# A change to a kernel

A Trainium2 kernel in Tile. Each change is traced through the code before it is run; then its result is given, and at the end why.

## The inputs

From the reference program:

~~~python
D_MODEL = 1024
BATCH = 1
SEQ = 256
DEPTH = 2
N_A = DEPTH // 2
N_B = DEPTH - N_A
N_DENSE = (DEPTH + 1) // 2
N_MOE = DEPTH // 2
CONV_WIDTH = 3
HEAD_DIM = 64
N_HEADS = D_MODEL // (2 * HEAD_DIM)
V_DIM = 2 * HEAD_DIM
D_FF = 256 * ((8 * D_MODEL // 3 + 255) // 256)
N_EXPERTS = 8
TOP_K = 2
D_FF_EXPERT = 7 * D_MODEL // 2
Q_BLOCK = 128
EPS = 1e-6
kernel_name = "yoco_shortconv_diffattn_moe"
_drawn_inputs = setup_inputs
def setup_inputs(seed: int = 0) -> dict:
    key = jax.random.key(seed)
    ks = jax.random.split(key, 24)
    D = D_MODEL
    f32 = jnp.float32
    def nrm(k, shape, scale):
        return jax.random.normal(k, shape, f32) * scale
    def gain(k, shape):
        return 1.0 + 0.02 * jax.random.normal(k, shape, f32)
    kv_width = 2 * N_HEADS * HEAD_DIM + N_HEADS * V_DIM
    return {
        "x": jax.random.normal(ks[0], (BATCH, SEQ, D), f32),
        "ln_mix": gain(ks[1], (DEPTH, D)),
        "ln_ffn": gain(ks[2], (DEPTH, D)),
        "conv_w_in": nrm(ks[3], (N_A, D, 3 * D), D ** -0.5),
        "conv_w": nrm(ks[4], (N_A, CONV_WIDTH, D), CONV_WIDTH ** -0.5),
        "conv_w_out": nrm(ks[5], (N_A, D, D), D ** -0.5),
        "ln_kv": gain(ks[6], (D,)),
        "w_kv": nrm(ks[7], (D, kv_width), D ** -0.5),
        "k_norm": gain(ks[8], (HEAD_DIM,)),
        "attn_w_q": nrm(ks[9], (N_B, D, 2 * N_HEADS * HEAD_DIM), D ** -0.5),
        "q_norm": gain(ks[10], (N_B, HEAD_DIM)),
        "lam_params": nrm(ks[11], (N_B, 4, HEAD_DIM), 0.1),
        "sub_norm": gain(ks[12], (N_B, V_DIM)),
        "attn_w_o": nrm(ks[13], (N_B, N_HEADS * V_DIM, D), (N_HEADS * V_DIM) ** -0.5),
        "ffn_w_gu": nrm(ks[14], (N_DENSE, D, 2 * D_FF), D ** -0.5),
        "ffn_w_down": nrm(ks[15], (N_DENSE, D_FF, D), D_FF ** -0.5),
        "router_w": nrm(ks[16], (N_MOE, D, N_EXPERTS), D ** -0.5),
        "moe_w_gu": nrm(ks[17], (N_MOE, N_EXPERTS, D, 2 * D_FF_EXPERT), D ** -0.5),
        "moe_w_down": nrm(ks[18], (N_MOE, N_EXPERTS, D_FF_EXPERT, D), D_FF_EXPERT ** -0.5),
    }
def setup_inputs(seed=0):
    import zlib
    import numpy as np
    out = dict(_drawn_inputs(seed))
    spreads = {}
    factors = {'ln_kv': 2.851, 'k_norm': 4.676, 'q_norm': 2.86, 'sub_norm': 3.72}
    for name, (base, spread) in spreads.items():
        noise = np.random.default_rng([zlib.crc32(name.encode()), seed]).standard_normal(out[name].shape)
        drawn = base * np.exp(spread * noise) if base else spread * noise
        out[name] = __import__('jax').numpy.asarray(drawn.astype(out[name].dtype))
    for name, factor in factors.items():
        out[name] = (out[name] * factor).astype(out[name].dtype)
    return out
~~~

## The kernel

This version passes the check below. Parts that the changes do not touch are left out, as marked.

~~~python
import math
from contextlib import ExitStack
from functools import partial
import concourse.bass as bass
import concourse.tile as tile
from concourse import mybir
from concourse._compat import with_exitstack
from concourse.masks import make_identity
F32 = mybir.dt.float32
F32R = mybir.dt.float32r
I32 = mybir.dt.int32
AF = mybir.ActivationFunctionType
# ... lines 13 to 15 left out
P = 128
EPS = 1e-6
NEG = -1e30
CUTS = [(0, 512), (512, 512)]
SPLIT, RAW, ROOMS, PAIRS = 4, 5, 7, 5
ORDER = "BBYYYXXXBBXXBYYSSSSXH"
WARM, N_WARM = 14, (0, 2, 2, 4)
GROUP, GROUPS, AT_ONCE = 32, 3, 2
SLOTS = GROUP * GROUPS
TURNS = [0, 5, 1, 2, 6, 3, 4, 7]
LIGHT = 5
CONV = [6, 7, 10, 13]
# ... lines 28 to 40 left out
def trunk(ctx: ExitStack, tc: tile.TileContext, x, ln_mix, ln_ffn, conv_w_in, conv_w, conv_w_out,
# ... lines 42 to 45 left out
    KD = D // P
    NT = x.shape[1] // P
    NE = moe_w_gu.shape[1]
    FE = moe_w_down.shape[2]
    F = ffn_w_down.shape[1]
    PE, ACT, DVE = mybir.EngineType.PE, mybir.EngineType.Activation, mybir.EngineType.DVE
    LAM_INIT = 0.8 - 0.6 * math.exp(-0.3)
    assert NT == 2 and KD == 8
    const = ctx.enter_context(tc.tile_pool(name="const", bufs=1))
    small = ctx.enter_context(tc.tile_pool(name="small", bufs=4))
    psum = ctx.enter_context(tc.tile_pool(name="psum", bufs=4, space=PSUM))
    split = ctx.enter_context(tc.tile_pool(name="split", bufs=SPLIT))
    rawp = ctx.enter_context(tc.tile_pool(name="raw", bufs=RAW))
    hTp = ctx.enter_context(tc.tile_pool(name="hT", bufs=3))
    pairs = ctx.enter_context(tc.tile_pool(name="pairs", bufs=PAIRS))
    rooms = ctx.enter_context(tc.tile_pool(name="rooms", bufs=ROOMS))
    n_ = [0]
    def nm(s):
        n_[0] += 1
        return f"{s}_{n_[0]}"
    def room(*dims, dt=F32, pool=rooms):
        t = pool.tile([P, 2048], F32, tag="raw", name=nm("room"))
        t = t.bitcast(dt) if dt is not F32 else t
        names = "abc"[:len(dims)]
        spec = f"p ({' '.join(names)}) -> p {' '.join(names)}"
        return t[:, :math.prod(dims)].rearrange(spec, **dict(zip(names, dims)))
# ... lines 72 to 84 left out
        for part in src:
# ... lines 86 to 151 left out
    def rows(acc, aT, w, first, last, outer="all", f0=0, at=(), cuts=CUTS):
# ... lines 153 to 189 left out
    ident = const.tile([P, P], F32, tag="ident", name="ident")
    make_identity(nc, ident)
    mhalf = const.tile([P, 16], F32, tag="mhalf", name="mhalf")
# ... lines 193 to 201 left out
    for _ in range(WARM):
# ... lines 203 to 236 left out
    def new_T():
        t = room(2, KD, P, dt=F32R, pool=hTp)
        return t[:, 0], t[:, 1]
    def untransposed(t):
        return t.rearrange("p k n -> p (k n)")
# ... lines 242 to 246 left out
    class Norm:
        def __init__(self):
            self.hT, self.r = {}, {}
        def half(self, t, b, acc=None):
# ... lines 251 to 255 left out
            for k in range(4):
                nc.tensor.transpose(pt[:, k], xs[t][:, (4 * b + k) * P:(4 * b + k + 1) * P], ident)
# ... lines 258 to 261 left out
        def turn(self, t, b, acc=None):
            def run():
                with tc.high_priority():
                    self.half(t, b, acc)
            return run
# ... lines 267 to 271 left out
    N = Norm()
# ... lines 273 to 278 left out
    bT, uT = room(KD, NT * P), room(KD, NT * P)
    z_ = [room(2, KD, P, dt=F32R) for _ in range(NT)]
    zT = [(z[:, 0], z[:, 1]) for z in z_]
    bc_, uz_ = room(2, NT, 512), room(2, NT, 512)
    def in_tile(c0, at=(), v=None):
        ps = [bank("A") for _ in range(NT)]
        cols(ps, N.of, halves(load(col_src(w, c0, 512)) if v is None else v, g_mix0), "t", at)
        return ps
    def to_T(src, dst):
        pt = bank3()
        for k in range(4):
            nc.tensor.transpose(pt[:, k], src[:, k * P:(k + 1) * P], ident)
# ... lines 291 to 293 left out
    def conv(h, t, u):
        def run():
            to_T(u[t], uT[:, 4 * h:4 * h + 4, t * P:(t + 1) * P])
            z = uz_[:, 1, t].rearrange("p (j n) -> p j n", n=P)
            for j in range(4):
                k = 4 * h + j
                nc.scalar.activation(z[:, j], uT[:, k, t * P:(t + 1) * P], AF.Copy, scale=cw[2][:, k:k + 1])
                for i in range(2):
                    c0 = 0 if t else 2 - i
                    nc.vector.scalar_tensor_tensor(z[:, j, c0:], uT[:, k, t * P - 2 + i + c0:(t + 1) * P - 2 + i],
                                                   cw[i][:, k:k + 1], z[:, j, c0:], op0=ALU.mult, op1=ALU.add)
# ... lines 305 to 312 left out
    at = [(CONV[0], N.turn(1, 0)), (CONV[1], N.turn(1, 1)), (CONV[2], N.rms(0)), (CONV[3], N.rms(1))]
    for h in range(2):
        b = scaled(in_tile(h * 512, at, None if h else w_in0), 0)
# ... lines 316 to 323 left out
        for t in range(NT):
            ut = uz_[:, 0, t]
            nc.vector.scalar_tensor_tensor(ut, pv[t], N.r[t], c[t], op0=ALU.mult, op1=ALU.mult)
            u.append(ut)
        at = [(3, conv(h, 0, u)), (6, conv(h, 1, u))]
    late_consts()
    acc = accs()
    rows(acc, zT, halves(load(row_src(conv_w_out[0], 0, 512))), True, False, "hh", 0,
         at=[(2, conv(1, 0, u)), (4, conv(1, 1, u))])
    N = Norm()
    rows(acc, zT, halves(load(row_src(conv_w_out[0], 512, 512))), False, True, "hh", 4,
         at=[(10, N.turn(0, 0, acc)), (12, N.turn(0, 1, acc))])
    def glu_T(a, n, ah, al):
        m = n // P
        pt = bank3()
        for k in range(m):
            nc.tensor.transpose(pt[:, k], a[:, k * P:(k + 1) * P], ident)
# ... lines 341 to 343 left out
    misc = room(2, 1024)
    act_ = room(4, 512)
    aT_ = [room(2, 2, 512, dt=F32R) for _ in range(2)]
    groups = [(f, min(512, F - f)) for f in range(0, F, 512)]
    groups.insert(1, groups.pop())
    pend = None
    for gi, (f, n) in enumerate(groups):
        pg = [bank() for _ in range(NT)]
        v = halves(load(col_src(ffn_w_gu[0], f, n)), g_ffn0)
        if gi == 0:
            cols(pg, N.of, v, "t", [(1, N.turn(1, 0, acc)), (3, N.turn(1, 1, acc)), (8, N.rms(0)),
# ... lines 355 to 359 left out
        for t in range(NT):
            a = act_[:, 2 * (gi % 2) + t]
            nc.scalar.activation(a[:, :n], pg[t][:, :n], AF.Silu, scale=N.r[t])
            act.append(a)
        pu = [bank() for _ in range(NT)]
# ... lines 365 to 369 left out
        def turn_act(n=n, act=act, aT=aT, gi=gi):
            for t in range(NT):
                aT.append(glu_T(act[t], n, aT_[gi % 2][:, t, 0], aT_[gi % 2][:, t, 1]))
        if pend:
            rows(acc, pend[0], halves(load(row_src(ffn_w_down[0], pend[1], pend[2]))), gi == 1, False,
                 at=[(4, turn_act)])
# ... lines 376 to 379 left out
    rows(acc, pend[0], halves(load(row_src(ffn_w_down[0], pend[1], pend[2]))), False, True, "hh",
         at=[(10, N2.turn(0, 0, acc)), (12, N2.turn(0, 1, acc))])
    N = N2
    places[:] = [[in_split] * 4]
    local = ctx.enter_context(tc.tile_pool(name="local", bufs=2, reuse_waits="tile"))
    misc = room(2, 1024)
    heads = [room(2, 4, NT * P, dt=F32R) for _ in range(3)]
    weights = [None, room(4, 2, NT * P)]
    probs = [None, room(2, 8, P, dt=F32R)]
    values = [room(4, 512, dt=F32R, pool=pairs) for _ in range(2)]
    weights[0] = misc[:, 1].rearrange("p (h c n) -> p h c n", h=4, c=2)
    probs[0] = room(2, 4, P, dt=F32R)
    sq_ = [0]
    mask = local.tile([P, 512], F32, tag="ah", name="mask", bufs=1)[:, :2 * P]
    nc.gpsimd.memset(mask, 0.0)
    nc.gpsimd.affine_select(mask[:, P:], mask[:, P:], pattern=[[-1, P]], compare_op=ALU.is_ge,
                            fill=NEG, base=0, channel_multiplier=1)
    class Normed:
        def __init__(self, ps, groups, width, pre):
            self.ps, self.groups, self.width = ps, groups, width
# ... lines 400 to 402 left out
            ss = small.tile([P, 8], F32, tag="gss", name=nm("gss"))[:, :groups]
            nc.vector.tensor_reduce(ss, sq.rearrange("p (g w) -> p g w", w=width), axis=AX.X, op=ALU.add)
            self.r = rstd_of(ss, groups, 1.0 / width, pre)
        def scale(self):
            g, w = self.groups, self.width
            self.kn = local.tile([P, 512], F32, tag="act", name=nm("kn"), bufs=3)
            nc.vector.tensor_tensor(self.kn.rearrange("p (g w) -> p g w", w=w),
                                    self.ps.rearrange("p (g w) -> p g w", w=w),
                                    self.r[:, :, None].to_broadcast([P, g, w]), op=ALU.mult)
        def turn(self, g, hi, lo):
            pt = bank3()
            for k in range(4):
                nc.tensor.transpose(pt[:, k], self.kn[:, k * P:(k + 1) * P], ident)
            evac_by(hi, lo, pt, g)
    class Heads:
        def __init__(self, ps, g, room):
            self.ps, self.g, self.n = ps, g, {}
            self.h, self.l = room[:, 0], room[:, 1]
        def norm(self, t):
            def run():
                self.n[t] = Normed(self.ps[t], 8, 64, N.r[t].to_broadcast([P, 8]))
# ... lines 424 to 426 left out
        def turn(self, t):
            s = slice(t * P, (t + 1) * P)
            return lambda: self.n[t].turn(self.g, self.h[:, :, s], self.l[:, :, s])
    def value(ps, t, room):
        return lambda: evac_by(room[:, 2 * t], room[:, 2 * t + 1], ps[t], N.r[t])
    class Softmax:
# ... lines 433 to 436 left out
        def scores(self, h0, n):
            q, k, nk = self.q, self.k, self.nk
            qs = slice(self.t * P, (self.t + 1) * P)
            def run():
                ps = [bank(), bank()]
                for h in range(h0, h0 + n):
                    for c in range(2):
                        d = slice(c * 64, c * 64 + 64)
                        mm3(ps[c][:, (h - h0) * nk:(h - h0 + 1) * nk], q.h[d, h, qs], q.l[d, h, qs],
                            k.h[d, h, :nk], k.l[d, h, :nk], True, True)
                for h in range(h0, h0 + n):
                    for c in range(2):
                        s = weights[self.t][:, h, c]
                        nc.vector.tensor_tensor_reduce(
                            out=s, in0=ps[c][:, (h - h0) * nk:(h - h0 + 1) * nk], in1=mask[:, 2 * P - nk:],
                            scale=1.0, scalar=-3.0e38, op0=ALU.add, op1=ALU.max,
# ... lines 453 to 470 left out
        def combine(self):
# ... lines 472 to 475 left out
            nc.gpsimd.tensor_tensor(p0, p0, p1, op=ALU.add)
        def turn(self):
            n = self.t + 1
            self.ph, self.pl = probs[self.t][:, 0], probs[self.t][:, 1]
            for b in range(n):
                pt = bank3()
                for j in range(4):
                    h, kb = divmod(4 * b + j, n)
                    nc.tensor.transpose(pt[:, j], self.sm[h, 0][:, kb * P:(kb + 1) * P], ident)
                evac(self.ph[:, 4 * b:4 * b + 4], self.pl[:, 4 * b:4 * b + 4], pt)
    mixed = {}
    def mix(sm, v, i):
        def run():
            n = sm.t + 1
            po = bank()
            for h in range(4):
                s = slice(h * P, (h + 1) * P)
# ... lines 493 to 500 left out
    def out_T(i, t):
        return lambda: mixed[i, t].turn(g_o, oT[t][0][:, 4 * i:4 * i + 4], oT[t][1][:, 4 * i:4 * i + 4])
# ... lines 503 to 505 left out
    ps_ = [[bank("A") for _ in range(NT)] for _ in src]
# ... lines 507 to 511 left out
    oT = [new_T() for _ in range(NT)]
    def part(i, j, f):
        return lambda: w_[i][j][f]()
    events = (
        N.turn(1, 0, acc), N.turn(1, 1, acc), N.rms(0), N.rms(1),
        k0.norm(0), k0.norm(1), k0.scale(0), k0.turn(0), k0.scale(1), k0.turn(1),
        q0.norm(0), q0.norm(1), q0.scale(0), q0.turn(0), q0.scale(1), q0.turn(1),
        s00.scores(0, 4), s00.join, s00.combine, s01.scores(0, 2), s01.scores(2, 2), s01.join, s01.combine,
        s00.turn, s01.turn,
        k1.norm(0), k1.norm(1), k1.scale(0), k1.turn(0), k1.scale(1), k1.turn(1),
        q1.norm(0), q1.norm(1), q1.scale(0), q1.turn(0), q1.scale(1), q1.turn(1),
        s10.scores(0, 4), s10.join, s10.combine, s11.scores(0, 2), s11.scores(2, 2), s11.join, s11.combine,
        s10.turn, s11.turn,
# ... lines 525 to 527 left out
        *(part(i, j, f) for i in range(1, 8) for j in range(4) for f in (1, 2)))
    events = list(zip(ATTENTION, events))
    def at(i):
        n = {8: 16, 10: 16}.get(i, 1)
        return [((math.floor(p) - 16 * i) // n, f) for p, f in sorted(events, key=lambda e: e[0])
                if 16 * i <= p < 16 * i + 16]
    def of_(i):
        return [p for q in w_[i] for p in q[0]]
    chunks = [(f, min(2048, FE - f)) for f in range(0, FE, 2048)]
    ring, ahead = [0], []
    def new_room():
        i = ORDER[ring[0] % len(ORDER)]
        ring[0] += 1
        return room(2048, pool={"X": rooms, "Y": pairs, "B": rawp, "S": split, "H": hTp}[i])
    def by_rows(t):
        return t.rearrange("p (i n) -> p i n", i=2)
    def gate_up_rooms(w, f, n, up):
        src = w.rearrange("(k p) (two n) -> two k p n", p=P, two=2)[up][:, :, f:f + n]
        return [[(slice(0, n), src[k])] for k in range(KD)]
    def down_rooms(w, f, n, apart=False):
        how = "(r p i) n -> r p i n" if n == 2048 else "(r i p) n -> r p i n"
        src = w[f:f + n].rearrange(how, p=P, i=2)
        if apart:
            return [[(slice(i * D, i * D + D), src[r][:, i]) for i in range(2)] for r in range(n // 256)]
        return [[(None, src[r])] for r in range(n // 256)]
    def load_room(parts):
        r = new_room()
        for c, src in parts:
            nc.sync.dma_start(by_rows(r) if c is None else r[:, c], src)
        return r
    def in_order(experts_, last=False):
        late_ = []
        for j, (gu, down) in enumerate(experts_):
            for f, n in chunks:
                m = len(late_) // 2
                yield from gate_up_rooms(gu, f, n, 0)
                yield from late_[:m]
                yield from gate_up_rooms(gu, f, n, 1)
                yield from late_[m:]
                late_ = down_rooms(down, f, n, last and j == NE - 1 and f + n == FE)
        yield from late_
    numbers = {}
    def weights_of(e):
# ... lines 571 to 584 stand in the diff
    info = [small.tile([P, 2], F32, tag=f"info{t}", name=f"info{t}", bufs=1) for t in range(NT)]
    for t in range(NT):
        nc.gpsimd.iota(info[t][:, :1], pattern=[[1, 1]], base=t * P + 1, channel_multiplier=1,
                       allow_small_or_imprecise_dtypes=True)
    dram = ctx.enter_context(tc.tile_pool(name="dram", bufs=1, space=bass.MemoryType.DRAM))
# ... lines 590 to 599 stand in the diff
                            base=-1, channel_multiplier=0)
    hh = [untransposed(i) for i in new_T()]
# ... lines 602 to 607 stand in the diff
        def __init__(self, t):
            self.t, self.xg = t, {}
            self.hf = hf[t].rearrange("p (k n) -> p k n", n=P)
            self.ss = small.tile([P, 2], F32, tag="ss2", name=nm("ss"))
        def residual(self, b):
            residual(acc2, self.t, b)
            if b:
                nc.sync.dma_start(before[self.t * P:self.t * P + P], xs[self.t])
        def gain(self, b):
            s = slice(b * 512, b * 512 + 512)
            self.xg[b] = local.tile([P, 512], F32, tag="act", name=nm("xg"), bufs=3)
            nc.vector.tensor_mul(self.xg[b], xs[self.t][:, s], g_row[b])
        def high(self, b):
            s = slice(b * 512, b * 512 + 512)
            nc.scalar.activation(hh[self.t][:, s], self.xg[b], AF.Copy)
        def low(self, b):
            s = slice(b * 512, b * 512 + 512)
            nc.vector.tensor_sub(hl[self.t][:, s], self.xg[b], hh[self.t][:, s].bitcast(F32))
        def turn(self, b):
            self.pt = bank3()
            for k in range(4):
                nc.tensor.transpose(self.pt[:, k], xs[self.t][:, (4 * b + k) * P:(4 * b + k + 1) * P], ident)
        def turned(self, b):
            nc.scalar.activation(self.hf[:, 4 * b:4 * b + 4], self.pt, AF.Copy)
        def rms(self):
# ... lines 633 to 635 left out
            nc.gpsimd.tensor_tensor(self.ss[:, 0:1], self.ss[:, 0:1], self.ss[:, 1:2], op=ALU.add)
# ... lines 637 to 643 left out
        def choose(self):
            self.lg = pl = small.tile([P, NE], F32, tag="lg", name=nm("lg"))
            nc.vector.tensor_copy(pl, self.pl[:, :NE])
            other = pl[:, None, :].to_broadcast([P, NE, NE])
            own = pl[:, :, None].to_broadcast([P, NE, NE])
# ... lines 649 to 651 left out
            nc.vector.tensor_tensor(eq, other, own, op=ALU.is_equal)
# ... lines 653 to 655 left out
            nc.vector.tensor_reduce(rank, gt, axis=AX.X, op=ALU.add)
            self.sel = local.tile([P, NE], F32, tag=f"sel{self.t}", name=nm("sel"), bufs=1)
            nc.vector.tensor_scalar(self.sel, rank, 2.0, None, op0=ALU.is_lt)
        def place(self):
            pp = bank()
            for t in range(self.t + 1):
                nc.tensor.matmul(pp[:, :NE], tri if t == self.t else ones, way[t].sel, start=t == 0, stop=t == self.t)
            self.pp = pp
# ... lines 664 to 669 stand in the diff
            nc.vector.tensor_reduce(mx, self.lg, axis=AX.X, op=ALU.max, negate=True)
            self.e = small.tile([P, NE], F32, tag="e", name=nm("e"))
            nc.scalar.activation(self.e, self.lg, AF.Exp, bias=mx)
        def gated(self):
            e = self.e
            nc.vector.tensor_mul(e, e, self.sel)
            es = small.tile([P, 1], F32, tag="es", name=nm("es"))
# ... lines 677 to 683 stand in the diff
            self.oh, self.ps = [], {}
            self.xe = xe_[0]
            xe_.append(xe_.pop(0))
        def one_hot(self, t):
            o = local.tile([P, P], F32R, tag="oh", name=nm("oh"))
            nc.vector.tensor_scalar(o, iota[:, :P], self.pos[t], None, op0=ALU.is_equal)
            self.oh.append(o)
        def products(self, b, t):
# ... lines 692 to 694 left out
                self.ps[b] = ps[:, :n * SLOTS].rearrange("p (j s) -> p j s", s=SLOTS)
            for j in range(n):
                for i, part in enumerate((hh[t], hl[t])):
                    nc.tensor.matmul(self.ps[b][:, j], part[:, (b + j) * P:(b + j + 1) * P], self.oh[t][:, :SLOTS],
                                     start=t + i + j == 0, stop=t == NT - 1 and i == 1 and j == n - 1)
        def out(self, b):
            if b // self.n % 2:
# ... lines 702 to 712 stand in the diff
            self.own = small.tile([P, 1], F32, tag="own", name=nm("own"))
            nc.vector.tensor_copy(self.own, pb[:, n:n + 1])
            nc.scalar.activation(self.way, pb[:, :NT * P], AF.Copy)
        def factors(self, pb):
            for g in range(GROUPS):
                nc.tensor.matmul(pb[:, g:g + 1], every[:, g], self.own, start=True, stop=True)
            self.r = small.tile([P, GROUPS], F32, tag="re", name=nm("re"))
            nc.vector.tensor_copy(self.r, pb[:, :GROUPS])
    class Fetch:
        r = None
        def __init__(self, pos, groups):
            self.pos, self.groups = pos, groups
            self.xe = xe_[0]
            xe_.append(xe_.pop(0))
        def one_hot(self):
            self.oh = []
            for t in range(NT):
                o = local.tile([P, P], F32, tag="oh", name=nm("oh"))
                nc.vector.tensor_scalar(o, iota[:, :P], self.pos[t], None, op0=ALU.is_equal)
                self.oh.append(o)
        def numbers(self):
            pb = misc_[0]
            n = 2
            for t in range(NT):
# ... lines 737 to 745 stand in the diff
            nc.vector.tensor_copy(got[:, :n], pb[:, :n])
            self.got, self.mine = got, got[:, 2:3] if n == 3 else got[:, :1]
            number = small.tile([P, 1], I32, tag="tokens", name=nm("tokens"))
            nc.vector.tensor_scalar(number, got[:, :1], -1.0, 0.0, op0=ALU.add, op1=ALU.max)
            m = self.groups * GROUP
            nc.gpsimd.indirect_dma_start(out=rows_[:m], out_offset=None, in_=before[:, :],
                                         in_offset=bass.IndirectOffsetOnAxis(ap=number[:m, :1], axis=0))
        def scale(self):
            self.way = local.tile([P, NT * P], F32R, tag="back", name=nm("back"))
            nc.vector.tensor_scalar(self.way, iota, self.mine, None, op0=ALU.is_equal)
            m = self.groups * GROUP
            nc.scalar.activation(rows_[:m], rows_[:m], AF.Copy, scale=self.got[:m, 1:2])
        def turn(self, b):
            pt = misc_[b].rearrange("p (k n) -> p k n", n=P)
            for k in range(4):
                nc.tensor.transpose(pt[:, k], rows_[:, (4 * b + k) * P:(4 * b + k + 1) * P], ident)
            for k in range(4):
                dst, g = self.xe[:, 4 * b + k], g_ffn1[:, 4 * b + k:4 * b + k + 1]
                if k % 2:
                    nc.vector.tensor_scalar(dst, pt[:, k, :SLOTS], g, None, op0=ALU.mult)
                else:
                    nc.scalar.activation(dst, pt[:, k, :SLOTS], AF.Copy, scale=g)
        def first_steps(self):
            return [self.one_hot, self.numbers]
        def last_steps(self):
            return [lambda: (self.scale(), self.turn(0)), lambda: self.turn(1)]
    def pos_of(e):
        return [posm[:, t, e:e + 1] for t in range(NT)]
    xe_ = [keep[:, i * KD * SLOTS:(i + 1) * KD * SLOTS].rearrange("p (k s) -> p k s", s=SLOTS) for i in range(2)]
    every = keep[:, 2 * KD * SLOTS:2 * KD * SLOTS + GROUPS * P].rearrange("p (g n) -> p g n", n=P)
    twice = keep[:, 15 * P:]
    acc2 = accs()
    with tc.manual_schedule(engines={PE, ACT, DVE}):
        W0, W1 = way
        g0 = Gather(pos_of(0), at_once=AT_ONCE)
# ... lines 781 to 783 left out
        for i in range(6):
            cols(ps_[i], N.of, of_(i), "t", at(i))
        fetch(2)
        g_row = [local.tile([P, 512], F32, tag="a" + i, name=nm("g_row"), bufs=1) for i in "hl"]
# ... lines 788 to 790 left out
        fetch(12)
        rows(acc2, oT, of_(6), True, False, "hk", 0, at(6))
        def warm(n):
            pw = bank()
            for _ in range(3 if n == 0 else 0):
                nc.tensor.transpose(pw[:, :P], ident, ident)
            for _ in range(n):
                nc.tensor.matmul(pw, hh[0][:, :P], hh[0][:, :512], start=True, stop=True)
        events += sorted(zip(ROUTE, (
            *(partial(f, b) for w in way for f in (w.residual, w.gain, w.high, w.low, w.turn, w.turned, w.products)
              for b in range(2)),
            *(f for w in way for f in (w.rms, w.choose, w.place, w.placed, w.gates, w.gated)),
            *(partial(g0.one_hot, t) for t in range(NT)),
            *(partial(g0.products, b, t) for t in range(NT) for b in range(0, KD, AT_ONCE)),
            *(partial(g0.out, b) for b in range(0, KD, AT_ONCE)),
# ... lines 806 to 811 stand in the diff
    acc_ = [bank("B") for _ in range(GROUPS)]
    for g in range(GROUPS):
        nc.gpsimd.tensor_copy(every[:, g].rearrange("p (j s) -> p j s", s=GROUP),
                              ident[:, None, g * GROUP:(g + 1) * GROUP].to_broadcast([P, P // GROUP, GROUP]))
    aT_e = [local.tile([P, 512], F32, tag="a" + i, name=nm("a" + i), bufs=1) for i in "hlm"]
    H = P // 2
    y_, rows_ = (untransposed(t).bitcast(F32) for t in new_T())
    nc.gpsimd.memset(y_[SLOTS:], 0.0)
    nc.gpsimd.memset(rows_[SLOTS:], 0.0)
    class Expert:
        def __init__(self, gather, gates, groups):
            self.gather, self.xe, self.gates, self.groups = gather, gather.xe, gates, range(groups)
        def wide(self, n, rooms_of, at=()):
            h = n // 4
            for k in range(KD):
                r = rooms_of()
                run_at(at, k)
                for g in self.groups:
                    x = self.xe[:, k, g * GROUP:(g + 1) * GROUP]
                    for j in range(4):
                        nc.tensor.matmul(gu_[g][32 * j:32 * j + 32, :h], x, r[:, j * h:j * h + h],
                                         start=k == 0, stop=k == KD - 1)
        def gated(self, n):
            h = n // 4
            self.s = []
            for g in self.groups:
                s = local.tile([P, 512], F32, tag="act", name=nm("act"), bufs=3)
                r = self.gather.r
                nc.scalar.activation(s[:, :h], gu_[g][:, :h], AF.Silu, scale=1.0 if r is None else r[:, g:g + 1])
                self.s.append(s)
        def act(self, n):
            h = n // 4
            for g, s in enumerate(self.s):
                r = self.gather.r
                if r is None:
                    nc.vector.tensor_mul(s[:, :h], gu_[g][:, :h], s[:, :h])
                else:
                    nc.vector.scalar_tensor_tensor(s[:, :h], gu_[g][:, :h], r[:, g:g + 1], s[:, :h],
                                                   op0=ALU.mult, op1=ALU.mult)
        def turn(self, n):
            h = n // 4
            for g in reversed(self.groups):
                ps = (misc_ + gu_[2:])[g]
                for c in range(h // P):
                    of = slice(c // 2 * 2 * P + c % 2, (c // 2 + 1) * 2 * P, 2) if n == 2048 else slice(c * P, c * P + P)
                    nc.tensor.transpose(ps[:, c * P:(c + 1) * P], self.s[g][:, of], ident)
                if g == 1:
                    nc.vector.tensor_copy(aT_e[g][:, :h], ps[:, :h])
                else:
                    nc.scalar.activation(aT_e[g][:, :h], ps[:, :h], AF.Copy)
        def block(self, n, g, i):
            j, c = divmod(i, n // 4 // P)
            return aT_e[g][:, c * P + j * GROUP:c * P + (j + 1) * GROUP]
        def down_last(self, n, rooms_of):
            m = n // P
            for i in range(m):
                if i % 2 == 0:
                    r = rooms_of()
                for h in range(2):
                    for g in self.groups:
                        j = 2 * h + (i + g) % 2
                        c = i % 2 * D + h * 512
                        nc.tensor.matmul(acc_[g][32 * j:32 * j + 32], self.block(n, g, i), r[:, c:c + 512],
                                         start=False, stop=i >= m - 2)
        def take_last(self):
            y = untransposed(new_T()[0]).bitcast(F32)
            for h in range(2):
                c = slice(h * 512, h * 512 + 512)
                nc.scalar.activation(y[:H, c], acc_[0][H * h:H * h + H], AF.Copy)
                nc.vector.tensor_copy(y[H:, c], acc_[1][H * h:H * h + H])
            for h in range(2):
                c = slice(h * 512, h * 512 + 512)
                for t in range(NT):
                    po = (misc_ + gu_)[2 * h + t]
                    nc.tensor.matmul(po, self.gather.way.bitcast(F32)[:, t * P:(t + 1) * P], y[:, c], start=True, stop=True)
                    nc.vector.scalar_tensor_tensor(xs[t][:, c], po, self.gates[t], xs[t][:, c], op0=ALU.mult, op1=ALU.add)
                store(h * 512, 512)
        def down(self, n, part, rooms_of, first=False, last=False):
            for i in part:
                r = rooms_of()
                for g in self.groups:
                    for j in range(4):
                        c = j % 2 * D + j // 2 * 512
                        nc.tensor.matmul(acc_[g][32 * j:32 * j + 32], self.block(n, g, 2 * i + j % 2), r[:, c:c + 512],
                                         start=first and i == 0, stop=last and i == part[-1])
        def take(self, h):
            c = slice(h * 512, h * 512 + 512)
            if h == 0:
                self.y = [untransposed(i) for i in new_T()]
            yh, yl = self.y
            if len(self.groups) < GROUPS:
                for g in self.groups:
                    s, ps = slice(H * g, H * g + H), acc_[g][H * h:H * h + H]
                    evac(yh[s, c], yl[s, c], ps)
                return
            for g in self.groups:
                to = y_[g * GROUP:(g + 1) * GROUP, c]
                nc.scalar.activation(to, acc_[g][64 * h:64 * h + 32], AF.Copy)
                nc.vector.tensor_add(to, acc_[g][64 * h + 32:64 * h + 64], to)
            evac(yh[:, c], yl[:, c], y_[:, c])
        def add(self, h, t):
            po = misc_[t]
            s = slice(h * 512, h * 512 + 512)
            for i, part in enumerate(self.y):
                nc.tensor.matmul(po, self.gather.way[:, t * P:(t + 1) * P], part[:, s], start=i == 0, stop=i == 1)
            nc.vector.scalar_tensor_tensor(xs[t][:, s], po, self.gates[t], xs[t][:, s], op0=ALU.mult, op1=ALU.add)
    def store(c=0, n=D):
# ... lines 919 to 927 stand in the diff
            n = chunks[i][1]
            at = {0: [], 1: []}
            if i == 0:
                ex[e] = Expert(slots.pop(e), gates(e), groups_of(e))
# ... lines 932 to 938 stand in the diff
                if i == (1 if e == 0 else 0):
                    at[0 if e == 0 else 1] += nxt.first_steps()
                if i == 1:
                    at[1] += nxt.last_steps()
                    slots[e + 1] = nxt
            def behind(half):
                if pend:
                    pe, pi = pend
                    m = chunks[pi][1] // 256
                    part = range(half * (m // 2), (half + 1) * (m // 2))
                    ex[pe].down(chunks[pi][1], part, rooms_of, pi == 0, half == 1 and pi == len(chunks) - 1)
            x = ex[e]
            x.wide(n, rooms_of, [(2 + j, f) for j, f in enumerate(at[0])])
            x.gated(n)
            behind(0)
            if late and pend is None:
                late()
            x.wide(n, rooms_of, [(2 + j, f) for j, f in enumerate(at[1])])
            x.act(n)
            behind(1)
            x.turn(n)
            if pend and i == 0:
                x = ex.pop(pend[0])
                x.take(0)
                x.take(1)
                later = [partial(x.add, h, t) for h in range(2) for t in range(NT)]
            pend = e, i
        x, n = ex.pop(pend[0]), chunks[-1][1]
        if late:
            x.down_last(n, rooms_of)
            x.take_last()
            return
        x.down(n, range(n // 256), rooms_of, False, True)
        for h in range(2):
            x.take(h)
            for t in range(NT):
                x.add(h, t)
    slots = {}
    most_i = small.tile([P, 1], I32, tag="mosti", name="most_i", bufs=1)
    number_i = small.tile([P, NE], I32, tag="numberi", name="number_i", bufs=1)
    room_for = small.tile([P, NE], F32, tag="roomfor", name="room_for", bufs=1)
    by_turn = [small.tile([P, 2, NE], F32, tag=f"byturn{t}", name=f"by_turn{t}", bufs=1) for t in range(NT)]
    def late():
        pc = misc_[0]
        for t in range(NT):
            nc.tensor.matmul(pc[:, :NE], ones, way[t].sel, start=t == 0, stop=t == NT - 1)
# ... lines 985 to 989 left out
        other = key[:, None, :].to_broadcast([P, NE, NE])
        own = key[:, :, None].to_broadcast([P, NE, NE])
# ... lines 992 to 994 left out
        nc.vector.tensor_tensor(eq, other, own, op=ALU.is_equal)
# ... lines 996 to 998 left out
        nc.vector.tensor_reduce(rank, gt, axis=AX.X, op=ALU.add)
        light = small.tile([P, NE], F32, tag="light", name="light", bufs=1)
        nc.vector.tensor_scalar(light, rank, LIGHT - 0.5, float(GROUP), op0=ALU.is_gt, op1=ALU.mult)
        nc.vector.tensor_scalar(room_for, light, -1.0, float(SLOTS), op0=ALU.mult, op1=ALU.add)
        nc.vector.tensor_add(cnt, cnt, light)
        most = small.tile([P, 1], F32, tag="most", name="most", bufs=1)
        nc.vector.tensor_reduce(most, cnt, axis=AX.X, op=ALU.max)
        nc.vector.tensor_copy(most_i, most)
        whose = small.tile([P, NE, NE], F32, tag="whose", name="whose", bufs=1)
        for i, r in enumerate(TURNS):
            nc.vector.tensor_scalar(whose[:, i], rank, float(r), None, op0=ALU.is_equal)
        def in_turn(to, of):
            p = small.tile([P, NE, NE], F32, tag="gt", name=nm("gt"), bufs=2)
            nc.vector.tensor_tensor(p, whose, of[:, None, :].to_broadcast([P, NE, NE]), op=ALU.mult)
            nc.vector.tensor_reduce(to, p, axis=AX.X, op=ALU.add)
        number = small.tile([P, NE], F32, tag="number", name="number", bufs=1)
        in_turn(number, iota[:, :NE])
        nc.vector.tensor_scalar(number, number, -1.0, None, op0=ALU.add)
        nc.vector.tensor_copy(number_i, number)
        for t in range(NT):
            in_turn(by_turn[t][:, 0], posm[:, t])
# ... lines 1020 to 1028 stand in the diff
            ctr = small.tile([P, 1], F32, tag="ctr", name=nm("ctr"), bufs=1)
            nc.vector.memset(ctr, 1.0)
            with tc.For_i(0, NE, 1) as i:
                me = small.tile([P, NE], F32, tag="me", name=nm("me"), bufs=1)
                nc.vector.tensor_scalar(me, iota[:, :NE], ctr, None, op0=ALU.is_equal)
                nc.vector.tensor_scalar(ctr, ctr, 1.0, None, op0=ALU.add)
                after = small.tile([P, NT, NE], F32, tag="after", name=nm("after"), bufs=1)
                nc.vector.scalar_tensor_tensor(after, posm, -float(more), room_for[:, None, :].to_broadcast([P, NT, NE]),
                                               op0=ALU.add, op1=ALU.subtract)
                pg_ = small.tile([P, 2, NT, NE], F32, tag="pg", name=nm("pg_"), bufs=1)
                for j, src in enumerate((after, gate)):
                    nc.vector.tensor_tensor(pg_[:, j], src, me[:, None, :].to_broadcast([P, NT, NE]), op=ALU.mult)
                one = small.tile([P, 2, NT], F32, tag="one", name=nm("one"), bufs=1)
                nc.vector.tensor_reduce(one, pg_, axis=AX.X, op=ALU.add)
                gu, down = (w[0, bass.ds(i, 1)].rearrange("o d n -> (o d) n") for w in (moe_w_gu, moe_w_down))
                todo = list(in_order([(gu, down)]))
                slots = {}
                slots[-1] = Fetch([one[:, 0, t:t + 1] for t in range(NT)], GROUPS)
# ... lines 1047 to 1053 stand in the diff
        'moe_w_down']
_OUTS = [((1, 256, 1024), 'float32')]
def kernel(**inputs):
    import numpy as _np
    import concourse.bacc as _bacc
    import concourse.tile as _tile
    from concourse import mybir as _mybir
# ... lines 1061 to 1063 left out
    for name in _INS:
        a = _np.ascontiguousarray(inputs[name])
        arrays[f"in_{name}_dram"] = a
        args.append(nc.dram_tensor(f"in_{name}_dram", a.shape, _mybir.dt.from_np(a.dtype), kind="ExternalInput").ap())
    for i, (shape, dtype) in enumerate(_OUTS):
        dt = _mybir.dt.from_np(_np.dtype(dtype))
        args.append(nc.dram_tensor(f"out_{i}_dram", shape, dt, kind="ExternalOutput").ap())
# ... lines 1071 to 1075 left out
~~~

## The check

Each version is built for the chip and then run in the instruction-level simulator with its race detector on. The run must end, and the outputs must be finite and agree with the reference within bounds. A version can fail by a data race, a semaphore race, a deadlock, NaN or inf, wrong values, a read of memory that it has not written, or a refusal by the build. The simulator fills memory that was never written with NaN and refuses most reads of bytes that still belong to an earlier tile. Tile gives a tile its slot at its first write; tiles of one tag take their slots in the order in which the code first writes them, while other ready work may be reordered; a deadlock over slots is found when the kernel is built.

## Change 1, to the kernel above

~~~diff
--- before.py
+++ after.py
@@ -571,14 +571,12 @@
         if e == 0:
             return moe_w_gu[0, 0], moe_w_down[0, 0]
         return tuple(w[0, bass.ds(numbers[e], 1)].rearrange("o d n -> (o d) n") for w in (moe_w_gu, moe_w_down))
-    srcs = in_order((weights_of(e) for e in range(NE)), True)
+    def all_rooms():
+        return in_order((weights_of(e) for e in range(NE)), True)
+    srcs = all_rooms()
     def fetch(n):
         for _ in range(n):
             ahead.append(load_room(next(srcs)))
-    def next_room():
-        if not ahead:
-            fetch(1)
-        return ahead.pop(0)
     iota = local.tile([P, NT * P], F32, tag="iota", name="iota", bufs=1)
     nc.gpsimd.iota(iota, pattern=[[1, NT * P]], base=1, channel_multiplier=0,
                    allow_small_or_imprecise_dtypes=True)
@@ -590,10 +588,6 @@
     before = dram.tile([NT * P, D], F32, name="before")
     ones = local.tile([P, P], F32, tag="ones", name="ones", bufs=1)
     nc.gpsimd.memset(ones, 1.0)
-    keep = room(2, 1024).rearrange("p a b -> p (a b)")
-    tri = keep[:, 15 * P:]
-    nc.gpsimd.affine_select(tri, ones, pattern=[[1, P]], compare_op=ALU.is_ge, fill=0.0, base=-1,
-                            channel_multiplier=-1)
     lower = local.tile([P, NE, NE], F32, tag="lower", name="lower", bufs=1)
     nc.gpsimd.memset(lower, 1.0)
     nc.gpsimd.affine_select(lower, lower, pattern=[[1, NE], [-1, NE]], compare_op=ALU.is_ge, fill=0.0,
@@ -602,6 +596,10 @@
     hl = room(NT, D, dt=F32R)
     hl = [hl[:, t] for t in range(NT)]
     hf = [untransposed(i).bitcast(F32) for i in new_T()]
+    keep = room(2, 1024).rearrange("p a b -> p (a b)")
+    tri = keep[:, 15 * P:]
+    nc.gpsimd.affine_select(tri, ones, pattern=[[1, P]], compare_op=ALU.is_ge, fill=0.0, base=-1,
+                            channel_multiplier=-1)
     posm = local.tile([P, NT, NE], F32, tag="posm", name="posm", bufs=1)
     gate = local.tile([P, NT, NE], F32, tag="gate", name="gate", bufs=1)
     class Route:
@@ -664,6 +662,9 @@
         def placed(self):
             pp = self.pp
             nc.vector.scalar_tensor_tensor(posm[:, self.t], pp[:, :NE], 1.0, self.sel, op0=ALU.add, op1=ALU.mult)
+            if self.t == NT - 1:
+                last = slice(P - 32, P)
+                nc.vector.tensor_tensor(first_i[last], pp[last, :1], self.sel[last, :1], op=ALU.add)
         def gates(self):
             nc.vector.tensor_scalar(self.lg, self.lg, self.rstd, None, op0=ALU.mult)
             mx = small.tile([P, 1], F32, tag="lmx", name=nm("lmx"))
@@ -677,7 +678,12 @@
             nc.vector.tensor_reduce(es, e, axis=AX.X, op=ALU.add)
             nc.vector.reciprocal(es, es)
             nc.vector.tensor_scalar(gate[:, self.t], e, es, None, op0=ALU.mult)
+    first_i = small.tile([P, 1], I32, tag="firsti", name="first_i", bufs=1)
     way = [Route(t) for t in range(NT)]
+    def twice_of(oh):
+        nc.vector.tensor_copy(twice.rearrange("p (g i s) -> p g i s", g=2, i=2),
+                              oh[:, :P // 2].rearrange("p (g s) -> p g s", g=2)[:, :, None, :]
+                              .to_broadcast([P, 2, 2, GROUP]))
     class Gather:
         def __init__(self, pos, banks=None, at_once=4):
             self.pos, self.banks, self.n = pos, banks, at_once
@@ -702,11 +708,15 @@
                 nc.vector.tensor_copy(self.xe[:, b:b + self.n], self.ps[b])
             else:
                 nc.scalar.activation(self.xe[:, b:b + self.n], self.ps[b], AF.Copy)
+        def turn(self, pb, t, groups):
+            oh = self.oh[t].bitcast(F32)
+            if groups < GROUPS:
+                twice_of(oh)
+                oh = twice
+            nc.tensor.transpose(pb[:, t * P:(t + 1) * P], oh, ident)
         def back(self, pb):
             self.way = local.tile([P, NT * P], F32R, tag="back", name=nm("back"))
             oh = [o.bitcast(F32) for o in self.oh]
-            for t in range(NT):
-                nc.tensor.transpose(pb[:, t * P:(t + 1) * P], oh[t], ident)
             n = NT * P
             for t in range(NT):
                 nc.tensor.matmul(pb[:, n:n + 1], oh[t], way[t].rstd, start=t == 0, stop=t == NT - 1)
@@ -737,9 +747,7 @@
                 nc.tensor.matmul(pb[:, :n], self.oh[t], info[t], start=t == 0, stop=t == NT - 1)
             if self.groups < GROUPS:
                 for t in range(NT):
-                    nc.vector.tensor_copy(twice.rearrange("p (g i s) -> p g i s", g=2, i=2),
-                                          self.oh[t][:, :H].rearrange("p (g s) -> p g s", g=2)[:, :, None, :]
-                                          .to_broadcast([P, 2, 2, GROUP]))
+                    twice_of(self.oh[t])
                     nc.tensor.matmul(pb[:, 2:3], twice, info[t][:, :1], start=t == 0, stop=t == NT - 1)
                 n = 3
             got = small.tile([P, 4], F32, tag="got", name=nm("got"))
@@ -806,6 +814,7 @@
             *(partial(warm, n) for n in N_WARM))),
             key=lambda e: e[0])
         rows(acc2, oT, of_(7), False, True, "kh", 4, at(7))
+        fetch(4)
         run_at(at(8), 0)
     gu_ = [bank("A") for _ in range(GROUPS)]
     misc_ = [bank("A"), bank("B")]
@@ -919,9 +928,7 @@
         for t in range(NT):
             queue = nc.scalar if t and c + n == D else nc.sync
             queue.dma_start(out[0, t * P:(t + 1) * P, c:c + n], xs[t][:, c:c + n])
-    def groups_of(e):
-        return GROUPS if e < 0 or TURNS[e] < LIGHT else GROUPS - 1
-    def experts(todo, slots, rooms_of, gates, late=None):
+    def experts(todo, slots, rooms_of, gates, groups_of, late=None):
         seq = [(e, i) for e in todo for i in range(len(chunks))]
         pend, later, ex = None, [], {}
         for e, i in seq:
@@ -932,7 +939,8 @@
             else:
                 at[0] += later
             if e == 0 and i == 0:
-                at[0] += [lambda: None, lambda: g0.back(misc_[1]), lambda: None, lambda: g0.factors(misc_[0])]
+                at[0] += [*(partial(g0.turn, misc_[1], t, groups_of(0)) for t in range(NT)), lambda: g0.back(misc_[1]),
+                          lambda: None, lambda: g0.factors(misc_[0])]
             if 0 <= e < NE - 1:
                 if i == 0:
                     nxt = Fetch([by_turn[t][:, 0, e + 1:e + 2] for t in range(NT)], groups_of(e + 1))
@@ -1020,9 +1028,22 @@
             in_turn(by_turn[t][:, 1], gate[:, t])
         for e in range(1, NE):
             numbers[e] = nc.values_load(number_i[:1, e:e + 1], engines=(mybir.EngineType.SP,), min_val=0, max_val=NE - 1)
-    with tc.manual_schedule(engines={PE, ACT, DVE}):
-        slots[0] = g0
-        experts(range(NE), slots, next_room, lambda e: [by_turn[t][:, 1, e:e + 1] for t in range(NT)], late)
+    given, there = list(ahead), (ring[0], list(xe_))
+    def program(groups):
+        ring[0], xe_[:] = there[0], there[1]
+        ahead, srcs = list(given), all_rooms()
+        for _ in given:
+            next(srcs)
+        def next_room():
+            return ahead.pop(0) if ahead else load_room(next(srcs))
+        with tc.manual_schedule(engines={PE, ACT, DVE}):
+            experts(range(NE), {0: g0}, next_room, lambda e: [by_turn[t][:, 1, e:e + 1] for t in range(NT)],
+                    lambda e: groups if e == 0 else GROUPS if TURNS[e] < LIGHT else GROUPS - 1, late)
+    n_first = nc.values_load(first_i[P - 1:, :1], min_val=0, max_val=NT * P)
+    with tc.If(n_first <= (GROUPS - 1) * GROUP) as fits:
+        program(GROUPS - 1)
+    with fits.Else():
+        program(GROUPS)
     n_most = nc.values_load(most_i[:1, :1], min_val=0, max_val=NT * P)
     with tc.If(n_most > SLOTS):
         for more in range(0, NT * P - (GROUPS - 1) * GROUP, SLOTS):
@@ -1047,7 +1068,7 @@
                 for step in slots[-1].first_steps() + slots[-1].last_steps():
                     step()
                 experts([-1], slots, lambda: load_room(todo.pop(0)),
-                        lambda e: [one[:, 1, t:t + 1] for t in range(NT)])
+                        lambda e: [one[:, 1, t:t + 1] for t in range(NT)], lambda e: GROUPS)
         store()
 _INS = ['x', 'ln_mix', 'ln_ffn', 'conv_w_in', 'conv_w', 'conv_w_out', 'ln_kv', 'w_kv', 'k_norm', 'attn_w_q',
         'q_norm', 'lam_params', 'sub_norm', 'attn_w_o', 'ffn_w_gu', 'ffn_w_down', 'router_w', 'moe_w_gu',
~~~

### Trace

1. The hunks in order.
 - `srcs` comes from a new `all_rooms()`, and the global `next_room` is removed.
 - `keep`/`tri` (pool `rooms`, tag "raw") move below `hh`, `hl`, `hf`.
 - `placed` gains a write of `first_i[96:128]`.
 - New I32 tile `first_i` (tag "firsti") and helper `twice_of`.
 - `Gather.turn` takes the transposes out of `back`.
 - `Fetch.numbers` calls `twice_of`.
 - `fetch(4)` follows the last `rows`.
 - `experts` receives `groups_of`; the step list of expert 0 changes.
 - The main expert run becomes `program(groups)`, traced under `tc.If`/`Else`.
 - The overflow call passes `lambda e: GROUPS`.

2. Who writes `first_i`, and is the value right? `tri` keeps 1 where `-1 + j - p >= 0`, so `pp[j]` counts selected tokens before row j; for t=1 the `ones` matmul adds all of tile 0. Row 127 plus `sel[127]` is therefore the total for expert 0. The read is `first_i[P - 1:, :1]`, partition 127, inside the written 96..127. Operands: one PSUM input (`pp`), one SBUF input, SBUF output, all starting at partition 96. The Trainium skill's PSUM page allows VectorE one PSUM tensor input, so the instruction is legal. Counts up to 256 are exact in fp32 and convert to I32.

3. Does moving `keep` leave `tri` unwritten or reorder slots? `ones` is set by `memset` before both positions. Between the old and new places only `lower` is written; `hh`, `hl` and `hf` are made but not written there. The first write of `keep` still precedes that of `hl`, which comes in `low`. `xe_`, `every` and `twice` are views made later. Closed.

4. `twice = keep[:, 15*P:]` covers the same bytes as `tri`. Could a copy into it hit a live `tri`? `tri` is last read in `place`, before `program`. `twice` belongs to the same tile, so the copy is ordered behind that matmul. In `turn`, t=0 copies and transposes into `pb[:, 0:128]`; t=1 copies again, a write after the first transpose's read on a tracked tile, then fills `pb[:, 128:256]`. Shapes: `oh[:, :64]` as (2,32), broadcast to (2,2,32) = 128 columns. The layout sum is 2·8·96 + 3·128 = 1920 = 15·128, so `xe_` and `every` are not touched.

5. Does the two-group branch give right values? With `n_first <= 64` positions 1..64 fill slots 0..63. `Expert` has `range(2)`. `take` puts `acc_[g][64h:64h+64]` at rows 64g..64g+63: 32 rows of j=2h and 32 of j=2h+1. `twice` repeats slots 0..31 in columns 0..31 and 32..63, and slots 32..63 in 64..127, so the product with `way` sums both partials. All 128 rows of `yh`, `yl` are written. For the factors, `own` is formed from the undoubled `oh`, so `every[:, g]` still picks slot 32g+s. With three groups `oh` is transposed undoubled, as before. Matches.

6. The step order for expert 0: `turn` 0 at k=2, `turn` 1 at k=3, `back` at k=4, an empty step at k=5, `factors` at k=6. `back` copies `pb[:, :256]` after both transposes and writes column 256 itself. `factors` uses `misc_[0]`; `late` uses it only after `behind(0)`. `gated` reads `r` after `wide` ends. All before use.

7. State across the two traced programs. `there` saves the ring index and `xe_`; each program restores both. g0 has already taken its `xe`, so Fetch 1 takes the other half in either branch. Each program makes a list copy of `given` and a new generator advanced by `len(given)`. The visible fetches are 2+12+4 = 18. Expert 0 yields 16 gate/up rooms, then 8+4+8+4 = 40, so 18 lies inside its second chunk. `weights_of(1)` is evaluated only past room 40, while `late()` runs after the first eight; `numbers` is therefore set within each branch. The last expert still gets `True`.

8. Do the four extra rooms fit? `ORDER` indices 14..17 are Y, S, S, S. The first 18 letters use B 5, Y 5, X 5, S 3 of pools of 5, 5, 7 and 4. `keep` and `hl` are the two other X rooms: 5+2 = 7. Letter 18 is the fourth S, so the fetch itself can be placed once earlier holders end. Some earlier holders (`values` in `pairs`, others) are read by events already traced before `fetch(4)`.

9. Can slots of outer tiles be reused inside a branch? Letter 21 is B again, the slot of the first given room, and `Fetch.one_hot` needs two "oh" slots (bufs=2) held by `g0.oh`. Both are read in the If and in the Else. A release that depends on accessors of both branches, taken as one straight line, would hold these slots through the If, and the build would find a deadlock. At run time only one branch executes, so reuse after the last read in that branch is safe if releases are kept per branch. The printed lines do not say which. This remains the one open risk, unproven.

10. Repeated work in `late()`: fixed names such as "light" and "most" are created in both branches with bufs=1, their uses ending within the branch. `most_i`, `by_turn` and `room_for` are outer tiles; `late()` writes them in whichever branch runs, before the later reads. No uninitialised read arises. That two tiles of one name are accepted is not settled by the printed lines.

11. PSUM: every expert's first `down` carries `start` at `i == 0` and g0's transposes go to `misc_[1]`. Accumulators are drained by `take` before `later` adds. Group 2's bank is simply unused by expert 0 in the small branch. The overflow loop still has three groups, with `room_for` unchanged: expert 0 overflows only past 96, which falls in the Else.

12. Weighing: arithmetic, layouts, names and branch state all close. The riskiest new access is the reading of `given` and `g0.oh` in both branches while rooms are reloaded; `given, there = list(ahead), (ring[0], list(xe_))` restores the traced state, and only one branch runs. The rival outcome is a slot deadlock at build, which no printed line proves. The forecast is a pass with moderate confidence.

Verdict before the run: it passes the check (chance of passing: 62 in 100).

### Result

The version deadlocked.

~~~text
DeadlockException: Deadlock detected!
Tile room_522_4117 (needed by I-4118, InstDMACopy from kernel.py::556) is waiting for a slot of tag 'raw' of pool 'raw' (bufs=5); all of that tag's slots are held by room_417_3305, room_418_3307, room_427_3325, room_428_3327, room_431_3333.
Tile room_524_4137 (needed by I-4138, InstDMACopy from kernel.py::556) is waiting for a slot of tag 'raw' of pool 'pairs' (bufs=5); all of that tag's slots are held by room_421_3313, room_422_3315, room_423_3317, room_432_3335, room_459_3598.
Tile room_529_4171 (needed by I-4172, InstDMACopy from kernel.py::556) is waiting for a slot of tag 'raw' of pool 'rooms' (bufs=7); all of that tag's slots are held by room_330_2405, room_424_3319, room_425_3321, room_426_3323, room_429_3329, room_430_3331, room_518_4084.
Tile oh_516_4072 (needed by I-4073, InstTensorScalarPtr from kernel.py::741) is waiting for a slot of tag 'oh' of pool 'local' (bufs=2); all of that tag's slots are held by oh_468_3627, oh_480_3675.
Tile room_541_4302 (needed by I-4303, InstDMACopy from kernel.py::556) is waiting for a slot of tag 'raw' of pool 'split' (bufs=4); all of that tag's slots are held by room_460_3600, room_461_3602, room_462_3604, room_540_4292.
If the tiles on a line above must be live at the same time, raise bufs= for their tag or give some of them another tag.
  line 1092, in kernel: with _tile.TileContext(nc, schedule_with_timeline_sim=True) as tc:
~~~

## Why change 1 failed

Another version passed the same check. Against the failing version:

~~~diff
--- before.py
+++ after.py
@@ -535,10 +535,13 @@
         return [p for q in w_[i] for p in q[0]]
     chunks = [(f, min(2048, FE - f)) for f in range(0, FE, 2048)]
     ring, ahead = [0], []
+    ring_ = []
     def new_room():
-        i = ORDER[ring[0] % len(ORDER)]
+        if len(ring_) < len(ORDER):
+            i = ORDER[len(ring_)]
+            ring_.append(room(2048, pool={"X": rooms, "Y": pairs, "B": rawp, "S": split, "H": hTp}[i]))
         ring[0] += 1
-        return room(2048, pool={"X": rooms, "Y": pairs, "B": rawp, "S": split, "H": hTp}[i])
+        return ring_[(ring[0] - 1) % len(ORDER)]
     def by_rows(t):
         return t.rearrange("p (i n) -> p i n", i=2)
     def gate_up_rooms(w, f, n, up):
@@ -709,14 +712,16 @@
             else:
                 nc.scalar.activation(self.xe[:, b:b + self.n], self.ps[b], AF.Copy)
         def turn(self, pb, t, groups):
-            oh = self.oh[t].bitcast(F32)
+            o = local.tile([P, P], F32, tag="oh", name=nm("oh"))
+            nc.vector.tensor_scalar(o, iota[:, :P], self.pos[t], None, op0=ALU.is_equal)
+            self.oh[t] = o
             if groups < GROUPS:
-                twice_of(oh)
-                oh = twice
-            nc.tensor.transpose(pb[:, t * P:(t + 1) * P], oh, ident)
+                twice_of(o)
+                o = twice
+            nc.tensor.transpose(pb[:, t * P:(t + 1) * P], o, ident)
         def back(self, pb):
             self.way = local.tile([P, NT * P], F32R, tag="back", name=nm("back"))
-            oh = [o.bitcast(F32) for o in self.oh]
+            oh = self.oh
             n = NT * P
             for t in range(NT):
                 nc.tensor.matmul(pb[:, n:n + 1], oh[t], way[t].rstd, start=t == 0, stop=t == NT - 1)
@@ -827,6 +832,7 @@
     y_, rows_ = (untransposed(t).bitcast(F32) for t in new_T())
     nc.gpsimd.memset(y_[SLOTS:], 0.0)
     nc.gpsimd.memset(rows_[SLOTS:], 0.0)
+    parts_ = [untransposed(i) for i in new_T()]
     class Expert:
         def __init__(self, gather, gates, groups):
             self.gather, self.xe, self.gates, self.groups = gather, gather.xe, gates, range(groups)
@@ -883,7 +889,7 @@
                         nc.tensor.matmul(acc_[g][32 * j:32 * j + 32], self.block(n, g, i), r[:, c:c + 512],
                                          start=False, stop=i >= m - 2)
         def take_last(self):
-            y = untransposed(new_T()[0]).bitcast(F32)
+            y = rows_
             for h in range(2):
                 c = slice(h * 512, h * 512 + 512)
                 nc.scalar.activation(y[:H, c], acc_[0][H * h:H * h + H], AF.Copy)
@@ -905,9 +911,7 @@
                                          start=first and i == 0, stop=last and i == part[-1])
         def take(self, h):
             c = slice(h * 512, h * 512 + 512)
-            if h == 0:
-                self.y = [untransposed(i) for i in new_T()]
-            yh, yl = self.y
+            yh, yl = parts_
             if len(self.groups) < GROUPS:
                 for g in self.groups:
                     s, ps = slice(H * g, H * g + H), acc_[g][H * h:H * h + H]
@@ -921,7 +925,7 @@
         def add(self, h, t):
             po = misc_[t]
             s = slice(h * 512, h * 512 + 512)
-            for i, part in enumerate(self.y):
+            for i, part in enumerate(parts_):
                 nc.tensor.matmul(po, self.gather.way[:, t * P:(t + 1) * P], part[:, s], start=i == 0, stop=i == 1)
             nc.vector.scalar_tensor_tensor(xs[t][:, s], po, self.gates[t], xs[t][:, s], op0=ALU.mult, op1=ALU.add)
     def store(c=0, n=D):
@@ -1028,9 +1032,21 @@
             in_turn(by_turn[t][:, 1], gate[:, t])
         for e in range(1, NE):
             numbers[e] = nc.values_load(number_i[:1, e:e + 1], engines=(mybir.EngineType.SP,), min_val=0, max_val=NE - 1)
+    fetch(len(ORDER) - len(ahead))
+    with tc.manual_schedule(engines={PE, ACT, DVE}):
+        for b in misc_ + acc_ + gu_:
+            nc.tensor.matmul(b[:, :1], ident, mhalf[:, :1], start=True, stop=True)
+        for t in aT_e:
+            nc.vector.memset(t[:, :1], 0.0)
+    for t in parts_:
+        nc.gpsimd.tensor_copy(t[:, :1], mhalf[:, :1])
+    for t in (most_i, number_i):
+        nc.gpsimd.memset(t, 0)
+    for t in (room_for, *by_turn):
+        nc.gpsimd.memset(t, 0.0)
     given, there = list(ahead), (ring[0], list(xe_))
     def program(groups):
-        ring[0], xe_[:] = there[0], there[1]
+        ring[0], xe_[:] = there
         ahead, srcs = list(given), all_rooms()
         for _ in given:
             next(srcs)
~~~

The change puts the expert run under `with tc.If(n_first <= (GROUPS - 1) * GROUP) as fits:` and `fits.Else()`, and traces both with `list(given)` and the same `g0`. Inside, `load_room` asks for new tiles of tag "raw" through `new_room`, and `one_hot` for new "oh" tiles. Those slots belong to tiles written before the If and read in both branches: the fetched rooms in `given`, and `g0.oh`. A tile is released after all its accessors, and these are written before the If and read inside it and its Else, which are scheduled together as one unit. So the first branch waits for slots that come free only after the whole If and Else. The message shows it: "oh" (bufs=2) is held by oh_468_3627 and oh_480_3675, the two tiles of `g0.oh`, and the five slots of pool 'raw' by rooms 417, 418, 427, 428 and 431, which match the five B letters of `given`. The order is from the message and Tile's release rule.

The repair removes the wait on both tags. `ring_` makes each room once and rewrites it, `fetch(len(ORDER) - len(ahead))` creates the rest of them before the If, and `turn` rebuilds the one-hots inside the branch, so the one-hot tiles written before the If are no longer read there. `parts_` and `rows_` replace `new_T()` inside branches. This cures the wait; it does not only silence the check.

On a chip. The build stops while the instructions are being ordered, so no program exists and nothing reaches a chip.

The trace in hindsight. Step 9 reached the place and its mechanism: "would hold these slots through the If, and the build would find a deadlock". It then left open whether releases are kept per branch, and step 12 dismissed the rival as something "no printed line proves". But a release depends on all accessors of a tile, and `program(GROUPS - 1)` and `program(GROUPS)` are both traced over the same `given` and `g0`. With `If` scheduled as a unit, counting bufs=2 for "oh" against `g0.oh`'s two tiles sufficed.

Step 8 says the extra fetch can be placed "once earlier holders end" and closes nothing. Its count is sound: indices 14 to 17 of `ORDER` are Y, S, S, S. By index, its letter 18 is indeed the fourth S. Step 9's "Letter 21 is B again" holds by index, but indices 18 to 20 (S, X, H) are new too. Step 7's restored counters concern only the Python lists, not slots. Step 12 says that `given, there = list(ahead), (ring[0], list(xe_))` restores the traced state, but that line only saves it; `program` restores it, and no slot comes free by that.

To carry over. When a body is traced in both an If and its Else, list every tile written before the If and read in either; if a branch needs a slot of the same pool and tag and those tiles fill `bufs`, the build deadlocks.
